# A change to a kernel

A Trainium2 kernel in raw Bass. Each change is traced through the code before it is run; then its result is given, and at the end why.

## The inputs

From the reference program:

~~~python
D_MODEL = 1024
BATCH = 1
SEQ = 256
DEPTH = 2
RMS_EPS = 1e-6
Q_BLOCK = 128
MLA_HEADS = 4
MLA_NOPE = 64
MLA_ROPE = 32
MLA_V = 64
MLA_Q_LORA = 256
MLA_KV_LORA = 128
MLA_WIDTH = MLA_HEADS * MLA_V
ROPE_THETA = 10000.0
GDN_HEADS = 4
GDN_DK = 128
GDN_DV = 128
GDN_CONV = 4
GDN_CHUNK = 64
GDN_WIDTH = GDN_HEADS * GDN_DV
MOBA_HEADS = 4
MOBA_DH = 64
MOBA_BLOCK = 256
MOBA_TOPK = 3
MOBA_WIDTH = MOBA_HEADS * MOBA_DH
T5_BUCKETS = 32
T5_MAX_DIST = 2048
MIX_WIDTH = MLA_WIDTH + GDN_WIDTH + MOBA_WIDTH
IN_SIZES = (
    MLA_Q_LORA, MLA_KV_LORA, MLA_ROPE, MLA_WIDTH,
    GDN_HEADS * GDN_DK, GDN_HEADS * GDN_DK, GDN_WIDTH, GDN_WIDTH,
    GDN_HEADS, GDN_HEADS,
    MOBA_WIDTH, MOBA_WIDTH, MOBA_WIDTH, MOBA_WIDTH,
)
IN_COLS = sum(IN_SIZES)
DEPTH_2 = 4
N_MIXERS = 3
PLE_DIM = 256
D_FF = 2816
EPS = 1e-6
HG_HEADS = 8
HG_DK = D_MODEL // HG_HEADS
HG_DV = D_MODEL // HG_HEADS
HG_CHUNK = 64
ML_HEADS = 4
ML_DQK = D_MODEL // 2 // ML_HEADS
ML_DV = D_MODEL // ML_HEADS
def setup_inputs(seed=0):
    out = dict(first_inputs(seed))
    for name, value in second_inputs(seed + 1).items():
        if name != "x":
            out[name + "_2"] = value
    return out
def setup_inputs(seed=0):
    import zlib
    import numpy as np
    out = dict(_drawn_inputs(seed))
    spreads = {}
    factors = {'norm_w': 3.719,
     'mla_q_norm': 8.0,
     'mla_kv_norm': 8.0,
     'gdn_norm_w': 6.54,
     'hg_lower_bounds_2': 2.766,
     'hg_g_norm_2': 4.325,
     'ml_norm_2': 7.71,
     'sw_q_norm_2': 8.0,
     'sw_k_norm_2': 8.0,
     'sw_sinks_2': 178.112}
    for name, (base, spread) in spreads.items():
        noise = np.random.default_rng([zlib.crc32(name.encode()), seed]).standard_normal(out[name].shape)
        drawn = base * np.exp(spread * noise) if base else spread * noise
        out[name] = __import__('jax').numpy.asarray(drawn.astype(out[name].dtype))
    for name, factor in factors.items():
        out[name] = (out[name] * factor).astype(out[name].dtype)
    return out
~~~

## The kernel

This version passes the check below. Parts that the changes do not touch are left out, as marked.

~~~python
import numpy as np
from contextlib import ExitStack
import concourse.bass as bass
from concourse import mybir
F32 = mybir.dt.float32
F32R = mybir.dt.float32r
ALU = mybir.AluOpType
ACT = mybir.ActivationFunctionType
AX = mybir.AxisListType
P = 128
S = 256
TT = S // P
D = 1024
KD = D // P
FF = 2816
FT = FF // P
CH = 1024
NS = 6
AHEAD = NS - 1
EPS = 1e-6
# ... lines 21 to 25 left out
    def up(self):
        self.n += 1
        return self.sem, 1
# ... lines 29 to 31 left out
    def made(self, back=0):
        return self.sem, max(self.n - back, 0)
    def at(self, value):
        return self.sem, value
class Kernel:
# ... lines 37 to 39 left out
        self.used = 0
# ... lines 41 to 54 left out
    def hi(self, act, c, i=0):
# ... lines 56 to 62 left out
    def lo(self, dve, c, i=0):
# ... lines 64 to 75 left out
    def products(self, pe, out, s, j0, width, rhs_hi, rhs_lo, first, last, start=None):
# ... lines 77 to 81 left out
    def rows(self, pe, out, s, j0, width, lhs_hi, lhs_lo, first, last, start=None):
# ... lines 83 to 87 left out
class Arena:
# ... lines 89 to 92 left out
        self.at, self.parts = 0, {}
    def __call__(self, name, width):
        if name not in self.parts:
            assert self.at + width <= self.size, (name, self.at + width)
            self.parts[name] = self.buf[:, self.at:self.at + width]
            self.at += width
        return self.parts[name]
def norm_to_x(k, gain):
    norm(k, gain)
# ... lines 102 to 104 left out
    def _(dve):
        dve.wait_ge(*k("rstd_ready").at(n))
        dve.wait_ge(*k("xn_lo_ready").made())
        dve.wait_ge(*k("square_ready").made())
        for m in range(KD):
            dve.scalar_tensor_tensor(out=k.x[:, m, :], in0=k.x[:, m, :], scalar=gain[:, m:m + 1],
                                     in1=k.rstd[:, :], op0=ALU.mult, op1=ALU.mult).then_inc(*k("x_ready").up())
    k.x_at = [k("x_ready").made(KD - 1 - m) for m in range(KD)]
# ... lines 113 to 119 stand in the diff
        act.wait_ge(*k.chunk_done.at(free or k.used))
# ... lines 121 to 132 stand in the diff
        for j in range(KD // 2):
            pool.wait_ge(*at[2 * j])
            pool.wait_ge(*at[2 * j + 1])
# ... lines 136 to 142 stand in the diff
    for m in range(KD):
        if m % 2 == 0:
            pe.wait_ge(*sq.made(KD // 2 - 1 - m // 2))
        for tt in range(TT):
            mm = pe.matmul(k.ps_sum[:, tt:tt + 1], k.xn[:, m, tt * P:(tt + 1) * P], k.ones[:, 0:1],
                           start=(m == 0 and tt == 0), stop=(m == KD - 1), skip_group_check=True)
    mm.then_inc(k("sum_sq_col").sem, 1)
def root_in(k, dve):
    n = k.norms
    dve.wait_ge(*k("sum_sq_col").at(n))
    dve.tensor_scalar(k.rcol[:, :], k.ps_sum[:, 0:TT], 1.0 / D, EPS, ALU.mult, ALU.add).then_inc(k("mean_sq_col").sem, 1)
# ... lines 154 to 170 left out
        mm = pe.matmul(k.ps_sum[:, tt * P:(tt + 1) * P], k.rspread[:, tt, :], k.ident, start=(tt == 0), stop=True,
                       skip_group_check=True)
# ... lines 173 to 178 left out
    block = k.block
    @block.tensor
    def _(pe):
        sum_squares(k, pe)
    @block.vector
    def _(dve):
        root_in(k, dve)
    @block.scalar
    def _(act):
        root(k, act)
    @block.vector
    def _(dve):
        spread_root(k, dve)
    @block.tensor
    def _(pe):
        rstd_rows(k, pe)
    @block.vector
    def _(dve):
        take_rstd(k, dve)
def ffn(k):
    block = k.block
    c0 = k.used
# ... lines 201 to 206 left out
    def tiles(eng, tile, last):
# ... lines 208 to 217 left out
    def _(pe):
# ... lines 219 to 246 left out
        tiles(pe, tile, lambda: down(FT - 1, c0 + 3 * FT - 1, 0))
    @block.scalar
    def _(act):
        def tile(t, i):
            g = at_g(t)
            k.hi(act, g + AHEAD, i)
            k.hi(act, g + 1 + AHEAD, i)
# ... lines 254 to 256 left out
            if t >= 2:
                act.wait_ge(*hr.at(b0 + t - 1 + 2 * i))
            act.activation(k.s[:, t % 2, :], k.ps_gu[t % 2][:, 0:S], ACT.Silu).then_inc(silu.sem, 1)
            if t >= 1:
# ... lines 261 to 267 stand in the diff
            g = at_g(t)
            k.lo(dve, g + AHEAD, i)
            k.lo(dve, g + 1 + AHEAD, i)
            if t == 0:
# ... lines 272 to 276 left out
            gu = k.ps_gu[t % 2][:, :].rearrange("p (n t) -> p n t", n=2)
# ... lines 278 to 281 left out
            dve.tensor_tensor(k.h[:, t % 2, :], k.s[:, t % 2, :], k.ps_gu[t % 2][:, S:2 * S], ALU.mult)\
               .then_inc(hr.sem, 1)
            if t >= 1:
                k.lo(dve, g + 2 + AHEAD, i)
# ... lines 286 to 295 stand in the diff
def residual(k, scale):
    xr = k("x_ready")
    @k.block.vector
    def _(dve):
        for j in range(KD // 2):
            if j < KD // 2 - 1:
                dve.wait_ge(*k("acc_bank_done").made(KD // 2 - 2 - j))
            else:
                dve.wait_ge(*k.chunk_done.at(k.used))
            dve.scalar_tensor_tensor(out=k.x[:, 2 * j:2 * j + 2, :], in0=k.ps_acc[:, j, :].rearrange("p (m t) -> p m t", m=2),
                                     scalar=scale, in1=k.x[:, 2 * j:2 * j + 2, :],
                                     op0=ALU.mult, op1=ALU.add).then_inc(*xr.up())
    k.x_at = [xr.made(KD // 2 - 1 - m // 2) for m in range(KD)]
def ple(k, layer):
    block = k.block
    c0 = k.used
    xr, ph, pl = k("x_ready"), k("p_hi_ready"), k("p_lo_ready")
    gate, prod = k("ple_gate_ready"), k("ple_gated")
# ... lines 314 to 319 left out
    def _(pool):
        pool.wait_ge(*k("p_loaded").made())
        pool.wait_ge(*k.chunk_done.at(c0))
        pool.tensor_copy(p_hi[:, :, :], k.p_all[:, layer, :, :]).then_inc(*ph.up())
        pool.wait_ge(*ph.made())
        pool.tensor_tensor(p_lo[:, :, :], k.p_all[:, layer, :, :], p_hi[:, :, :], ALU.subtract).then_inc(*pl.up())
    @block.tensor
    def _(pe):
        def gate_tile(m):
# ... lines 329 to 332 left out
            else:
                pe.wait_ge(*gate.at(g0 + m - 1))
# ... lines 335 to 345 left out
        for j in range(2):
            c = c0 + 2 + j
            k.wait_chunk(pe, c)
            for m in range(KD):
                mm = k.products(pe, k.ps_acc[:, m // 2, (m % 2) * S:(m % 2 + 1) * S], c % NS, m * P, P,
# ... lines 351 to 357 left out
    def _(act):
        for j in range(2):
            k.hi(act, c0 + j + AHEAD)
        root(k, act)
        for m in range(KD):
            if m >= 1:
                k.hi(act, c0 + 1 + m + AHEAD)
            act.wait_ge(*scaled.at(z0 + m + 1))
# ... lines 366 to 372 stand in the diff
            k.lo(dve, c0 + j + AHEAD)
        root_in(k, dve)
        spread_root(k, dve)
        take_rstd(k, dve)
        dve.wait_ge(*k("h_hi_ready").made())
        dve.wait_ge(*k("rstd_ready").at(k.norms))
        for m in range(KD):
# ... lines 380 to 386 stand in the diff
            if m >= 2:
                dve.wait_ge(*xr.at(x0 + m - 1))
            dve.tensor_tensor(k.h[:, m % 2, :], k.s[:, m % 2, :],
                              k.ps_acc[:, m // 2, (m % 2) * S:(m % 2 + 1) * S], ALU.mult).then_inc(*prod.up())
    @block.gpsimd
    def _(pool):
        for m in range(KD):
            pool.wait_ge(*prod.at(r0 + m + 1))
# ... lines 395 to 400 stand in the diff
        act.wait_ge(*k("logits_ready").made())
        act.dma_start(k.p_all[:, :, :, :], io["p"]).then_inc(*k("p_loaded").up_dma())
def setup(nc, ctx, io, n_chunks, n_vec, n_const=1):
    k = Kernel(nc, ctx, n_chunks)
    k.w_dram = io["w"]
    k.w_raw = k.sb("w_raw", [P, NS, CH])
# ... lines 407 to 409 left out
    k.xn = k.sb("xn", [P, KD, S])
    k.xn_hi = k.sb("xn_hi", [P, KD, S], F32R)
    k.xn_lo = k.sb("xn_lo", [P, KD, S], F32R)
# ... lines 413 to 416 left out
    k.xn_free = None
# ... lines 418 to 423 left out
    k.ones = k.sb("ones", [P, P])
# ... lines 425 to 427 left out
    k.t5 = k.sb("t5", [33, 4])
    k.ba = k.sb("ba", [P, 16])
    k.tiny = k.sb("tiny", [P, 16])
# ... lines 431 to 436 stand in the diff
    k.ps_sum = ctx.enter_context(nc.psum_tensor("ps_sum", [P, 2 * S], F32))
    k.ps_misc = ctx.enter_context(nc.psum_tensor("ps_misc", [P, 2 * S], F32))
    k.w_loaded = [k(f"w_loaded{s}") for s in range(NS)]
    k.w_hi_ready, k.w_lo_ready, k.chunk_done = k("w_hi_ready"), k("w_lo_ready"), k("chunk_done")
    k.gu_read = [k("product_read_act").made()] * 2
    k.side_read = [k("product_read_dve").made()] * 2
    k.block = ctx.enter_context(nc.Block())
    return k
def start(k, io):
    block = k.block
# ... lines 447 to 463 left out
    def _(pool):
        pool.memset(k.ones[:, :], 1.0).then_inc(*k("ones_ready").up())
    k.x_at = [k("x_loaded").made()] * KD
    @block.scalar
    def _(act):
        act.wait_ge(*k("gains_loaded").made())
def first_splits(k):
    block = k.block
    @block.scalar
    def _(act):
        for c in range(AHEAD):
            k.hi(act, c)
    @block.vector
    def _(dve):
        for c in range(AHEAD):
            k.lo(dve, c)
    @block.tensor
    def _(pe):
        pe.wait_ge(*k("ones_ready").made())
CONSTS = {}
# ... lines 484 to 488 left out
    at = sum(p.shape[1] for p in _parts)
# ... lines 490 to 524 left out
def con(k, name, a=0, b=None):
    lo, hi = CONSTS[name]
# ... lines 527 to 529 left out
def project(k, tiles, x_hi, x_lo, kt=KD, first=None, scaled=True, with_rstd=False, side=False):
    block, made, up = tools(k)
    c0 = k.used
# ... lines 533 to 540 left out
    def reads(engine, eng, split):
        for t, (who, rows, width, work) in enumerate(tiles):
# ... lines 543 to 556 left out
            if engine == "dve" and who == "mul":
                if rows:
                    for tt in range(TT):
                        ins = eng.tensor_scalar(work[:, tt, :], ps[:, tt * P:tt * P + width], k.rcol[:, tt:tt + 1],
                                                None, ALU.mult)
                else:
                    ins = eng.tensor_tensor(work, ps[:, 0:S], k.rstd[:, :], ALU.mult)
# ... lines 564 to 568 left out
            if who == engine:
                if scaled:
                    eng.wait_ge(*sc.at(s0 + order.index(t) + 1))
                else:
                    eng.wait_ge(*k.chunk_done.at(c0 + t + 1))
# ... lines 574 to 578 left out
    def _(act):
        reads("act", act, k.hi_for)
    @block.vector
    def _(dve):
        reads("dve", dve, k.lo_for)
# ... lines 584 to 589 left out
        for t, (who, rows, width, work) in enumerate(tiles):
# ... lines 591 to 609 left out
    n = len(tiles)
# ... lines 611 to 616 left out
    k.used += n
# ... lines 618 to 620 left out
def split_y(k):
    block, made, up = tools(k)
    xh, xl = k("xn_hi_ready"), k("xn_lo_ready")
    h0 = xh.n
# ... lines 625 to 639 stand in the diff
    split_y(k)
    def add(m):
        return lambda dve, ps: dve.tensor_tensor(k.x[:, m, :], k.x[:, m, :], ps[:, 0:S], ALU.add)
    k.x_at = project(k, [("dve", False, P, add(m)) for m in range(KD)], k.xn_hi, k.xn_lo, first=xn_parts(k),
                     scaled=False)
class Attention:
    def __init__(self, k, n, q, kk, v, scale, bias, gate, y0, slopes=None, sink=None):
        self.k, self.q, self.kk, self.v, self.scale, self.bias = k, q, kk, v, scale, bias
        self.gate, self.y0, self.slopes, self.sink = gate, y0, slopes, sink
        A, H = k.arena, 4
# ... lines 650 to 658 left out
        block, made, up = tools(self.k)
# ... lines 660 to 673 left out
    def weights(self):
        block, made, up = tools(self.k)
        for tq in range(2):
# ... lines 677 to 680 left out
            def _(dve):
                dve.wait_ge(*self.scores_at[tq])
                dve.wait_ge(*made("transposed"))
                if self.slopes is None:
                    dve.scalar_tensor_tensor(out=L, in0=ps[:, tq, :, 0:K], scalar=self.scale, in1=self.bias(tq),
                                             op0=ALU.mult, op1=ALU.add).then_inc(*up("logits_ready"))
                else:
                    for h in range(4):
                        ins = dve.scalar_tensor_tensor(out=L[:, h, :], in0=self.bias(tq), scalar=self.slopes[h],
                                                       in1=ps[:, tq, h, 0:K], op0=ALU.mult, op1=ALU.add)
                    ins.then_inc(*up("logits_ready"))
# ... lines 692 to 701 left out
            def _(act):
# ... lines 703 to 705 left out
                for h in range(4):
                    ins = act.activation(L[:, h, :], L[:, h, :], ACT.Exp, bias=neg[:, h:h + 1],
# ... lines 708 to 710 left out
    def values(self, fill=((), ())):
        k = self.k
        block, made, up = tools(k)
        H = 4
        pt0, pt1 = self.pt0, self.pt1
        for tq in range(2):
# ... lines 717 to 719 left out
            def _(dve):
                dve.wait_ge(*self.exp_at[tq])
                if self.sink is not None:
                    dve.tensor_tensor(total, total, es, ALU.add).then_inc(*up("row_sum_ready"))
# ... lines 724 to 759 left out
        def _(dve):
            dve.wait_ge(*made("transposed"))
            dve.tensor_copy(pt1, k.ps_misc[:, :].rearrange("p (h t) -> p h t", h=H)).then_inc(*up("misc_free"))
        @block.tensor
        def _(pe):
            pe.wait_ge(*made("y_ready"))
# ... lines 766 to 772 left out
            mm.then_inc(*up("heads_ready"))
        @block.vector
        def _(dve):
            dve.wait_ge(*made("heads_ready"))
            heads = k.ps_sum[:, :].rearrange("p (m t) -> p m t", m=2)
            y = k.xn[:, self.y0:self.y0 + 2, :]
            if self.gate is None:
                dve.tensor_copy(y, heads).then_inc(*up("y_ready"))
# ... lines 781 to 786 stand in the diff
    H = 4
    cq = A("cq", 3 * S).rearrange("p (m t) -> p m t", m=3)
    sq = A("sq", 3 * S).rearrange("p (m t) -> p m t", m=3)
    rs = A("rs", 2 * S)
# ... lines 791 to 794 left out
    gate = A("gate", 2 * S).rearrange("p (m t) -> p m t", m=2)
    cos, sin = con(k, "rope")[64:96, :], con(k, "rope")[96:128, :]
    project(k, [("mul", False, P, cq[:, m, :]) for m in range(3)], k.xn_hi, k.xn_lo, first=xn_parts(k), with_rstd=True)
    if meanwhile is not None:
        meanwhile()
    c0 = k.used
    @block.tensor
    def _(pe):
        s = c0 % NS
        k.wait_chunk(pe, c0)
# ... lines 805 to 815 left out
    def _(act):
        k.hi_for(act, c0)
        act.wait_ge(*made("product_read_dve"))
        act.activation(sq, cq, ACT.Square).then_inc(*up("square_ready"))
    @block.vector
    def _(dve):
        k.lo_for(dve, c0)
        dve.wait_ge(*k.chunk_done.at(c0 + 1))
# ... lines 824 to 829 left out
        dve.tensor_tensor(t1[64:96, 1, :], k.ps_acc[96:128, 0, 0:S], sin, ALU.mult).then_inc(*up("acc_read"))
        dve.wait_ge(*made("acc_read"))
        for h in range(H):
            ins = dve.tensor_tensor(kh[64:96, h, :], t1[64:96, 0, :], t1[64:96, 1, :], ALU.add)
        ins.then_inc(*up("rope_keys"))
    @block.tensor
    def _(pe):
        pe.wait_ge(*made("square_ready"))
# ... lines 838 to 842 left out
        mm.then_inc(*up("sum_sq_ready"))
# ... lines 844 to 852 left out
    def _(act):
        act.wait_ge(*made("latent_rstd"))
        act.activation(rs, rs, ACT.Sqrt).then_inc(*up("latent_rstd"))
    @block.vector
    def _(dve):
        dve.wait_ge(*made("latent_rstd"))
        for m in range(3):
            ins = dve.scalar_tensor_tensor(out=sq[:, m, :], in0=cq[:, m, :], scalar=vec[:, m:m + 1],
                                           in1=rs[:, (m // 2) * S:(m // 2 + 1) * S], op0=ALU.mult, op1=ALU.mult)
        ins.then_inc(*up("latent_ready"))
    @block.scalar
    def _(act):
        act.wait_ge(*made("latent_ready"))
        act.activation(k.lat_hi[:, :, :], sq, ACT.Copy).then_inc(*up("latent_hi_ready"))
    @block.vector
    def _(dve):
        dve.wait_ge(*made("latent_hi_ready"))
        dve.tensor_tensor(k.lat_lo[:, :, :], sq, k.lat_hi[:, :, :], ALU.subtract).then_inc(*up("latent_lo_ready"))
# ... lines 871 to 921 left out
    def _(act):
        act.wait_ge(*made("product_read_dve"))
        act.activation(gate, gate, ACT.Silu).then_inc(*up("gate_ready"))
    @block.tensor
    def _(pe):
        pe.wait_ge(*made("keys_ready"))
# ... lines 928 to 935 left out
    block, made, up = tools(k)
# ... lines 937 to 940 left out
    def _(dve):
        dve.memset(k.t5[32:33, :], 1.0).then_inc(*up("t5_one"))
        dve.wait_ge(*made("t5_one"))
        dve.wait_ge(*made("t5_table_loaded"))
        dve.tensor_copy(rep[0:33, :, :], k.t5[0:33, :].unsqueeze(2).to_broadcast([33, 4, P])).then_inc(*up("t5_rep"))
    @block.tensor
    def _(pe):
        pe.wait_ge(*made("t5_rep"))
        for h in range(4):
            mm = pe.matmul(k.ps_acc[:, h, :], rep[0:33, h, :], con(k, "t5_hot")[0:33, :], start=True, stop=True)
        mm.then_inc(*up("t5_rows"))
    @block.vector
    def _(dve):
        dve.wait_ge(*made("t5_rows"))
        dve.tensor_copy(row, k.ps_acc[:, :, :]).then_inc(*up("acc_read"))
# ... lines 956 to 963 left out
def moba_buffers(k):
    A = k.arena
    kz = A("moba_kz", 4 * S).rearrange("p (h t) -> p h t", h=4)
    @k.block.gpsimd
    def _(pool):
        pool.wait_ge(*k("heads_ready").made())
        pool.wait_ge(*k("y_ready").made())
        pool.memset(kz, 0.0).then_inc(*k("kz_zero").up())
    two = lambda name: A(name, 2 * S).rearrange("p (m t) -> p m t", m=2)
    return two("moba_q"), kz, two("moba_v"), two("moba_gate")
def moba(k, buffers, others):
    block, made, up = tools(k)
    H = 4
    q, kz, v, gate = buffers
# ... lines 978 to 983 left out
    def _(act):
        act.wait_ge(*made("kz_zero"))
# ... lines 986 to 988 left out
    def _(act):
        act.wait_ge(*made("product_read_dve"))
        act.activation(gate, gate, ACT.Silu).then_inc(*up("gate_ready"))
    @block.tensor
    def _(pe):
        pe.wait_ge(*made("product_read_act"))
        pe.wait_ge(*made("product_read_dve"))
    @block.vector
    def _(dve):
        dve.wait_ge(*made("t5_loaded"))
# ... lines 999 to 1006 left out
def gdn(k, vec):
    block, made, up = tools(k)
    A = k.arena
    H, TAPS, G = 4, 4, 8
# ... lines 1011 to 1014 left out
    sq = A("sq", 8 * S)
    rs = A("rs", 8 * S)
    acc_flat = k.s[:, :, :].rearrange("p b t -> p (b t)")
    conv_w, gain, a_log, dt_bias = vec[:, 0:48], vec[:, 48:49], vec[:, 49:53], vec[:, 53:57]
    c0 = k.used
# ... lines 1020 to 1025 left out
    def _(pool):
        pool.wait_ge(*made("y_ready"))
        pool.wait_ge(*made("heads_ready"))
        pool.memset(raw[:, :, 0:3], 0.0).then_inc(*up("conv_pad_ready"))
# ... lines 1030 to 1076 left out
    def _(act):
        act.wait_ge(*z_read)
        act.activation(z, z, ACT.Silu).then_inc(*up("gate_ready"))
# ... lines 1080 to 1099 left out
        act.activation(low, low, ACT.Ln, bias=1.0).then_inc(*up("gate_exp"))
    @block.vector
    def _(dve):
        dve.wait_ge(*made("gate_exp"))
        dve.scalar_tensor_tensor(out=g, in0=aa, scalar=0.0, in1=low, op0=ALU.max, op1=ALU.add).then_inc(*up("gate_step"))
        dve.wait_ge(*made("gate_step"))
        dve.scalar_tensor_tensor(out=view(g), in0=view(g), scalar=-1.0, in1=g8[:, 8, 0:4].unsqueeze(1).to_broadcast([P, 2, 4]),
                                 op0=ALU.mult, op1=ALU.mult).then_inc(*up("gate_step"))
    big = lambda name: A(name, G * P)
    four = lambda ap: ap.rearrange("p (n c) -> p n c", n=G)
    ET, LT, AT, T, U, Y = (big(n) for n in ("ET", "LT", "AT", "T", "U", "Y"))
    Lm = [big("Lm0"), big("Lm1")]
# ... lines 1112 to 1114 left out
    acc01, acc23 = k.ps_acc[:, 0:2, :], k.ps_acc[:, 2:4, :]
    grep, brep = Y, Lm[0]
    @block.vector
    def _(dve):
        dve.wait_ge(*made("gate_step"))
        dve.tensor_copy(four(grep), g.unsqueeze(2).to_broadcast([P, G, P]))
        dve.tensor_copy(four(brep), beta.unsqueeze(2).to_broadcast([P, G, P])).then_inc(*up("gates_spread"))
# ... lines 1122 to 1135 left out
    def _(dve):
# ... lines 1137 to 1139 left out
        for n in range(G):
            ins = dve.tensor_scalar(four(ET)[:, n, :], bank(acc01, n), gc[:, n:n + 1], 0.0, ALU.subtract, ALU.min)
# ... lines 1142 to 1144 left out
    def _(act):
        act.wait_ge(*made("decay_args"))
        act.activation(ET, ET, ACT.Exp)
        act.activation(ke_s, ke_s, ACT.Exp)
        act.activation(kb_s, gc, ACT.Exp)
        act.activation(acc_flat, acc_flat, ACT.Exp).then_inc(*up("decay_exp"))
    @block.vector
    def _(dve):
        dve.wait_ge(*made("decay_exp"))
        dve.tensor_tensor(four(ET), four(ET), con(k, "upper").unsqueeze(1).to_broadcast([P, G, P]), ALU.mult)
        dve.tensor_tensor(kb_s, kb_s, beta, ALU.mult).then_inc(*up("decay_ready"))
        dve.tensor_copy(LT, brow).then_inc(*up("acc_read"))
    conv(4, 8)
    @block.scalar
    def _(act):
        act.wait_ge(*made("conv_silu_ready"))
        act.activation(sq, qkv[:, 0:8, :].rearrange("p m t -> p (m t)"), ACT.Square).then_inc(*up("square_ready"))
    conv(8, 9)
    for half in range(2):
# ... lines 1164 to 1172 left out
    def _(dve):
        dve.wait_ge(*made("sum_sq_ready"))
        dve.tensor_scalar(rs, k.ps_acc[:, :, :].rearrange("p j c -> p (j c)"), 1e-6, None, ALU.add).then_inc(*up("acc_read"))
    conv(9, 10)
    @block.scalar
    def _(act):
        act.wait_ge(*made("acc_read"))
        act.activation(rs, rs, ACT.Ln).then_inc(*up("rs_step"))
        act.wait_ge(*made("rs_step"))
        act.activation(rs, rs, ACT.Exp, scale=-0.5).then_inc(*up("rs_step"))
# ... lines 1183 to 1224 left out
    def _(act):
        act.wait_ge(*made("k_turned"))
        for j in range(2):
            act.activation(kN[:, j * 4 * P:(j + 1) * 4 * P], gu[j], ACT.Copy).then_inc(*up("kN_ready"))
# ... lines 1229 to 1236 left out
    def _(act):
        act.wait_ge(*made("v_turned"))
        for j in range(2):
            act.activation(vN[:, j * 4 * P:(j + 1) * 4 * P], gu[j], ACT.Copy).then_inc(*up("vN_ready"))
            k.gu_read[j] = made("vN_ready")
# ... lines 1242 to 1287 left out
        def _(act):
            for g in range(2):
                act.wait_ge(*yr[g].made())
                act.activation(part(Y, g), acc01[:, g, :], ACT.Copy).then_inc(*ys[g].up())
# ... lines 1292 to 1342 left out
    def _(act):
        act.wait_ge(*made("U0_ready"))
        for j in range(2):
            act.activation(U0[:, j * 4 * P:(j + 1) * 4 * P], gu[j], ACT.Copy).then_inc(*up("U0_copied"))
        k.gu_read = [made("U0_copied")] * 2
    @block.vector
    def _(dve):
        dve.wait_ge(*made("W_ready"))
        dve.tensor_copy(WT, acc01[:, 0, :]).then_inc(*up("W_copied"))
    @block.tensor
    def _(pe):
        pe.wait_ge(*made("U0_copied"))
        for h in range(H):
            mm = pe.matmul(bank(acc01, 4 + h), h4(ke, h), four(U0)[:, h, :], start=(h == 0), stop=True, skip_group_check=True)
        mm.then_inc(*up("S_ready"))
    @block.scalar
    def _(act):
        act.wait_ge(*made("S_ready"))
        act.activation(ST, acc01[:, 1, :], ACT.Copy).then_inc(*up("S_copied"))
    @block.tensor
    def _(pe):
        pe.wait_ge(*made("S_copied"))
        pe.wait_ge(*made("W_copied"))
        for h in range(H):
            mm = pe.matmul(bank(acc01, h), h4(WT, h), h4(ST, h), start=(h == 0), stop=True, skip_group_check=True)
        mm.then_inc(*up("WS_ready"))
    @block.vector
    def _(dve):
        dve.wait_ge(*made("WS_ready"))
        dve.tensor_tensor(UN, U0[:, 4 * P:8 * P], acc01[:, 0, :], ALU.subtract).then_inc(*up("U_ready"))
    @block.tensor
    def _(pe):
        for h in range(H):
            out = acc23[:, h // 2, (h % 2) * S:(h % 2 + 1) * S]
            pe.matmul(out[:, 0:P], four(U0)[:, h, :], four(AT)[:, h, :], start=(h % 2 == 0), stop=True, skip_group_check=True)
            pe.matmul(out[:, P:S], h4(ST, h), h4(qg, h), start=False, stop=False, skip_group_check=True)
        pe.wait_ge(*made("U_ready"))
        for h in range(H):
# ... lines 1381 to 1425 stand in the diff
    K, N = w.shape
    return w.reshape(K // P, P, N // P, P).transpose(2, 1, 0, 3).reshape(N // P, P, -1)
def as_rows(w):
# ... lines 1429 to 1433 left out
    at = np.cumsum([0, 256, 128, 32, 256, 512, 512, 512, 512, 4, 4, 256, 256, 256, 256])
# ... lines 1435 to 1444 left out
def first_layer(k, v, meanwhile=None):
# ... lines 1446 to 1451 left out
    q, kz, val, gate = buffers
# ... lines 1453 to 1466 left out
def lower_bounds(k, raw):
    block, made, up = tools(k)
    L = k.lbw
# ... lines 1470 to 1473 left out
    def _(dve):
        dve.tensor_reduce(part(4), raw.rearrange("p (l m) -> p m l", l=4), AX.X, ALU.max).then_inc(*up("bounds_step"))
        dve.wait_ge(*made("bounds_step"))
        dve.tensor_tensor(e4.rearrange("p (l m) -> p l m", l=4), raw.rearrange("p (l m) -> p l m", l=4),
                          part(4).unsqueeze(1).to_broadcast([P, 4, KD]), ALU.subtract).then_inc(*up("bounds_step"))
    @block.scalar
    def _(act):
        act.wait_ge(*made("bounds_step"))
        act.activation(e4, e4, ACT.Exp).then_inc(*up("bounds_exp"))
# ... lines 1483 to 1494 left out
def hgrn(k, g_norm, lb):
    block, made, up = tools(k)
    A = k.arena
    H = 8
    q, kk, f = A("q", H * S), A("k", H * S), A("f", H * S)
    f2 = A("f2", H * S)
    v = A("v", 2 * H * P).rearrange("p (k c) -> p k c", k=2)
    gate = A("gate", H * S)
# ... lines 1503 to 1512 left out
    def _(act):
        act.wait_ge(*made("y_ready"))
        act.wait_ge(*made("acc_read"))
# ... lines 1516 to 1518 left out
    def _(dve):
        dve.wait_ge(*made("product_read_act"))
        if lb is not None:
            for h in range(H):
                dve.tensor_scalar(m(f, h), m(f, h), lb[1][:, h:h + 1], lb[0][:, h:h + 1], ALU.mult, ALU.add)
                ins = dve.tensor_scalar(m(kk, h), m(kk, h), lb[1][:, h:h + 1], None, ALU.mult)
# ... lines 1525 to 1530 left out
    HG = 4
# ... lines 1532 to 1534 left out
    at = 0
# ... lines 1536 to 1538 left out
    for lv in range(-1, LEVELS + 1):
        s = 0 if lv < 0 else 1 << lv
        for g in range(2):
            h0 = HG * g
# ... lines 1543 to 1562 left out
            def _(dve):
                dve.wait_ge(*sc.made())
                for tt in range(2):
                    src = bank(tt).rearrange("p (h t) -> p h t", h=HG)
                    dst = at0[:, h0:h0 + HG, 0:P] if tt == 0 else at1[:, h0:h0 + HG, :]
                    if lv < 0:
                        ins = dve.tensor_tensor(dst, src, ident, ALU.mult)
                    elif lv < LEVELS:
# ... lines 1571 to 1573 left out
                        ins = dve.copy_predicated(dst, mask, src)
                    elif tt == 0:
                        ins = dve.tensor_copy(at0[:, h0:h0 + HG, P:S], src)
                ins.then_inc(*cp.up())
# ... lines 1578 to 1581 left out
                def _(dve):
                    dve.tensor_tensor(q[:, n], q[:, n], f[:, n], ALU.mult).then_inc(*dq.up())
                @block.gpsimd
                def _(pool):
                    pool.wait_ge(*sc.made())
                    pool.memset(k.tiny[:, g:g + 1], 0.0).then_inc(*dk.up())
            elif lv < LEVELS:
# ... lines 1589 to 1604 left out
                def _(pool):
# ... lines 1606 to 1609 left out
                    pool.tensor_tensor(blocks(kk)[:, :, 0, :], blocks(kk)[:, :, 0, :], second, ALU.mult).then_inc(*dk.up())
            q_done[g], k_done[g] = dq.made(), dk.made()
    @block.tensor
    def _(pe):
        pe.wait_ge(*cp.made())
        for h in range(H):
            out = k.ps_acc[:, h // 2, (h % 2) * S:(h % 2 + 1) * S]
# ... lines 1617 to 1632 stand in the diff
    block, made, up = tools(k)
    @block.vector
    def _(dve):
        dve.wait_ge(*made("y_ready"))
        dve.wait_ge(*made("end_of_mixer"))
        dve.tensor_copy(k.tiny[:, 15:16], k.xn[:, 7, 0:1]).then_inc(*up("end_of_mixer"))
        dve.wait_ge(*made("end_of_mixer"))
        dve.tensor_copy(k.tiny[:, 14:15], k.xn[:, 7, 0:1]).then_inc(*up("acc_read"))
def mlstm(k, b_if, norm_g):
    block, made, up = tools(k)
    A = k.arena
    H, G = 4, 8
# ... lines 1645 to 1647 left out
    gate = A("gate", KD * S)
    rows = A("rows", 2 * G * P)
    r, mrow, em, den = (A(n, H * S) for n in ("r", "mrow", "em", "den"))
# ... lines 1651 to 1656 left out
    def _(act):
        act.wait_ge(*made("y_ready"))
        act.wait_ge(*made("acc_read"))
# ... lines 1660 to 1667 left out
    def _(dve):
        dve.wait_ge(*made("product_read_dve"))
        dve.tensor_tensor(gates[:, 0:2, :], gates[:, 0:2, :], b_if.unsqueeze(1).to_broadcast([P, 2, 8]), ALU.add)\
           .then_inc(*up("gate_step"))
    @block.scalar
    def _(act):
        act.wait_ge(*made("gate_step"))
        act.activation(raw, raw, ACT.Tanh, scale=1.0 / CAP).then_inc(*up("gate_exp"))
# ... lines 1676 to 1684 left out
    def _(act):
        act.wait_ge(*made("gate_step"))
        act.activation(lsm, low, ACT.Exp).then_inc(*up("gate_exp"))
        act.wait_ge(*made("gate_exp"))
        act.activation(lsm, lsm, ACT.Ln, bias=1.0).then_inc(*up("gate_exp"))
# ... lines 1690 to 1722 left out
    def _(act):
        act.wait_ge(*made("gate_rows_ready"))
        act.activation(r, k.ps_acc[:, 0:2, :].rearrange("p j c -> p (j c)"), ACT.Copy).then_inc(*up("r_ready"))
    @block.vector
    def _(dve):
# ... lines 1728 to 1730 left out
        for h in range(H):
            ins = dve.tensor_tensor_scan(m(mrow, h), m(r, h), m(r, h), 0.0, ALU.max, ALU.max)
# ... lines 1733 to 1736 left out
        for h in range(H):
            dve.tensor_scalar(m(w0, h), m(mrow, h), rc[:, h:h + 1], 0.0, ALU.subtract, ALU.max)
            ins = dve.tensor_scalar(mp(w1, h), m(mrow, h)[:, P:S], rc[:, 4 + h:5 + h], 0.0, ALU.subtract, ALU.max)
        ins.then_inc(*up("decay_args"))
    @block.scalar
    def _(act):
        act.wait_ge(*made("decay_args"))
        act.activation(w0, w0, ACT.Exp, scale=-1.0)
        act.activation(w1, w1, ACT.Exp, scale=-1.0)
        act.activation(em, em, ACT.Exp).then_inc(*up("decay_exp"))
    @block.vector
    def _(dve):
# ... lines 1749 to 1751 left out
        for d in (diag0, diag1):
            ins = dve.tensor_tensor(d, d, upper.unsqueeze(1).to_broadcast([P, H, P]), ALU.mult)
# ... lines 1754 to 1777 left out
    def _(pe):
# ... lines 1779 to 1791 left out
        mm.then_inc(*up("heads_ready"))
    @block.scalar
    def _(act):
        act.wait_ge(*made("den_ready"))
        for j in range(2):
            act.activation(den[:, j * 2 * S:(j + 1) * 2 * S], k.ps_gu[j][:, :], ACT.Abs).then_inc(*up("den_abs"))
        act.wait_ge(*made("heads_ready"))
        act.activation(rows, k.ps_acc[:, :, :].rearrange("p j c -> p (j c)"), ACT.Square).then_inc(*up("square_ready"))
    @block.vector
    def _(dve):
        dve.wait_ge(*made("den_abs"))
        dve.tensor_tensor(den, den, em, ALU.max).then_inc(*up("den_step"))
        dve.wait_ge(*made("den_step"))
        dve.scalar_tensor_tensor(out=den, in0=den, scalar=EPS, in1=den, op0=ALU.mult, op1=ALU.mult).then_inc(*up("den_step"))
    @block.tensor
    def _(pe):
        pe.wait_ge(*made("square_ready"))
# ... lines 1809 to 1813 left out
        mm.then_inc(*up("sum_sq_ready"))
    @block.vector
    def _(dve):
        dve.wait_ge(*made("sum_sq_ready"))
        dve.wait_ge(*made("den_step"))
        for j in range(2):
            dve.scalar_tensor_tensor(out=den[:, j * 2 * S:(j + 1) * 2 * S], in0=k.ps_gu[j][:, :], scalar=1.0 / 256,
                                     in1=den[:, j * 2 * S:(j + 1) * 2 * S], op0=ALU.mult, op1=ALU.add)\
               .then_inc(*up("head_sums_read"))
    k.gu_read = [made("head_sums_read")] * 2
    @block.scalar
    def _(act):
        act.wait_ge(*made("head_sums_read"))
        act.activation(den, den, ACT.Ln).then_inc(*up("rs_step"))
        act.wait_ge(*made("rs_step"))
        act.activation(den, den, ACT.Exp, scale=-0.5).then_inc(*up("rs_step"))
    @block.vector
# ... lines 1831 to 1842 stand in the diff
    A = k.arena
    q = A("q", 10 * S).rearrange("p (m t) -> p m t", m=10)
    sq = A("sq", 10 * S).rearrange("p (m t) -> p m t", m=10)
    rs = A("rs", 10 * S).rearrange("p (m t) -> p m t", m=10)
# ... lines 1847 to 1849 left out
    def _(pool):
        pool.wait_ge(*made("y_ready"))
        pool.wait_ge(*made("acc_read"))
        pool.memset(kz, 0.0).then_inc(*up("kz_zero"))
    @block.scalar
    def _(act):
        act.wait_ge(*made("y_ready"))
        act.wait_ge(*made("acc_read"))
    project(k, [("mul", False, P, q[:, m, :]) for m in range(10)], k.xn_hi, k.xn_lo, first=xn_parts(k), with_rstd=True)
# ... lines 1859 to 1861 left out
    def _(act):
        act.wait_ge(*made("product_read_dve"))
        act.activation(sq, q, ACT.Square).then_inc(*up("square_ready"))
    sums = lambda m: (k.ps_acc[:, m // 2, :] if m < 8 else k.ps_misc[:, :])[:, (m % 2) * S:(m % 2 + 1) * S]
    @block.tensor
    def _(pe):
        pe.wait_ge(*made("square_ready"))
# ... lines 1869 to 1873 left out
        mm.then_inc(*up("sum_sq_ready"))
    @block.vector
    def _(dve):
        dve.wait_ge(*made("sum_sq_ready"))
        dve.tensor_scalar(rs[:, 0:8, :].rearrange("p m t -> p (m t)"), k.ps_acc[:, :, :].rearrange("p j c -> p (j c)"),
                          1.0 / 64, EPS, ALU.mult, ALU.add).then_inc(*up("acc_read"))
# ... lines 1880 to 1882 left out
    def _(act):
        act.wait_ge(*made("misc_free"))
        act.activation(rs, rs, ACT.Ln).then_inc(*up("rs_step"))
        act.wait_ge(*made("rs_step"))
        act.activation(rs, rs, ACT.Exp, scale=-0.5).then_inc(*up("rs_step"))
    @block.vector
    def _(dve):
        dve.wait_ge(*made("rs_step"))
# ... lines 1891 to 1920 left out
def ple_chunks(w_gate, w_proj):
    gate = as_columns(w_gate)
# ... lines 1923 to 1934 left out
    def _(sp):
        sp.wait_ge(*k("x_ready").made())
        sp.dma_start(out, k.x[:, :, :]).then_inc(*k("stored").up_dma())
        sp.wait_ge(*k("stored").made())
VEC_FIRST, VEC_SECOND = 68, 4 * KD
N_VEC = 2 * VEC_FIRST + KD + 4 * VEC_SECOND + 4 * KD + 2 + (8 + KD) + (2 + 16)
def build(nc, io, out, n_chunks):
    with ExitStack() as ctx:
# ... lines 1943 to 1945 left out
        at = [0]
# ... lines 1947 to 1956 left out
        for layer in range(4):
            gain = lambda n: gains[layer][:, n * KD:(n + 1) * KD]
# ... lines 1959 to 2025 left out
~~~

## The check

Each version is built for the chip and then run in the instruction-level simulator with its race detector on. The run must end, and the outputs must be finite and agree with the reference within bounds. A version can fail by a data race, a semaphore race, a deadlock, NaN or inf, wrong values, a read of memory that it has not written, or a refusal by the build. The simulator fills memory that was never written with NaN and refuses most reads of bytes that still belong to an earlier tile. The race detector takes semaphore waits and drains, with what follows from them, as order. Queue order serves between TensorE's matmuls and transposes, except in the row-tile case below; on another engine it does not order a compute instruction's write after an earlier compute instruction's read, whatever the distance. It also counts as data races, when nothing orders them, two engines on one PSUM bank and 32-partition quadrant, reads included; two matmuls from different row tiles of one tiling mode into one bank and quadrant; and two Pool instructions in which different Q7 cores both read or both write the same 16 partitions, the cores being counted from each operand's start partition. A wait on an engine's compute instruction covers its earlier compute instructions. Most reads of SBUF or PSUM bytes last written under another tensor's name are refused, padding included.

## Change 1, to the kernel above

~~~diff
--- before.py
+++ after.py
@@ -113,7 +113,7 @@
 def norm(k, gain):
     block = k.block
     xh, xl, sq = k("xn_hi_ready"), k("xn_lo_ready"), k("square_ready")
-    h0, free, at = xh.n, k.xn_free, k.x_at
+    h0, free, at, late = xh.n, k.xn_free, k.x_at, k.late
     hi, lo, x = k.xn_hi, k.xn_lo, k.x
     @block.scalar
     def _(act):
@@ -121,12 +121,16 @@
         for m in range(KD):
             act.wait_ge(*at[m])
             act.activation(hi[:, m, :], x[:, m, :], ACT.Copy, scale=gain[:, m:m + 1]).then_inc(*xh.up())
+        if late is not None:
+            k.hi(act, late)
     @block.vector
     def _(dve):
         for m in range(KD):
             dve.wait_ge(*xh.at(h0 + m + 1))
             dve.scalar_tensor_tensor(out=lo[:, m, :], in0=x[:, m, :], scalar=gain[:, m:m + 1], in1=hi[:, m, :],
                                      op0=ALU.mult, op1=ALU.subtract).then_inc(*xl.up())
+        if late is not None:
+            k.lo(dve, late)
     k.xn_at = [xl.made(KD - 1 - m) for m in range(KD)]
     @block.gpsimd
     def _(pool):
@@ -136,7 +140,7 @@
             pair = x[:, 2 * j:2 * j + 2, :]
             pool.tensor_tensor(k.xn[:, 2 * j:2 * j + 2, :], pair, pair, ALU.mult).then_inc(*sq.up())
     k.norms += 1
-    k.xn_free = None
+    k.xn_free = k.late = None
 def sum_squares(k, pe):
     n, sq = k.norms, k("square_ready")
     pe.wait_ge(*k("misc_free").made())
@@ -261,7 +265,7 @@
                 k.hi(act, g + 2 + AHEAD, i)
             act.wait_ge(*hr.at(b0 + t + 1 + 2 * i))
             act.activation(k.h_hi[:, t % 2, :], k.h[:, t % 2, :], ACT.Copy).then_inc(hh.sem, 1)
-        tiles(act, tile, lambda: k.hi(act, c0 + 3 * FT - 1 + AHEAD))
+        tiles(act, tile, lambda: None)
     @block.vector
     def _(dve):
         def tile(t, i):
@@ -286,10 +290,11 @@
             dve.wait_ge(*hh.at(b0 + t + 1 + 2 * i))
             dve.tensor_tensor(k.h_lo[:, t % 2, :], k.h[:, t % 2, :], k.h_hi[:, t % 2, :], ALU.subtract)\
                .then_inc(hl.sem, 1)
-        tiles(dve, tile, lambda: k.lo(dve, c0 + 3 * FT - 1 + AHEAD))
+        tiles(dve, tile, lambda: None)
     for s in (silu, hr, hh, hl, sc):
         s.n += FT
     k("acc_bank_done").n += KD // 2 - 1
+    k.late = k.used - 1 + AHEAD
     k.xn_free = k.used - 2
     k.used += 3 * FT
     residual(k, 0.5)
@@ -366,7 +371,6 @@
             if m >= 2:
                 act.wait_ge(*prod.at(r0 + m - 1))
             act.activation(k.s[:, m % 2, :], k.ps_gu[m % 2][:, 0:S], ACT.Sigmoid).then_inc(*gate.up())
-        k.hi(act, c0 + 1 + KD + AHEAD)
     @block.vector
     def _(dve):
         for j in range(2):
@@ -380,7 +384,8 @@
             out = k.ps_gu[m % 2][:, 0:S]
             dve.wait_ge(*k.chunk_done.at(gc(m) + 1))
             dve.tensor_tensor(out, out, k.rstd[:, :], ALU.mult).then_inc(*scaled.up())
-            k.lo(dve, c0 + 2 + m + AHEAD)
+            if m >= 1:
+                k.lo(dve, c0 + 1 + m + AHEAD)
             dve.wait_ge(*gate.at(g0 + m + 1))
             if m == 0:
                 dve.wait_ge(*k.chunk_done.at(c0 + 4))
@@ -395,6 +400,7 @@
             pool.tensor_tensor(k.x[:, m, :], k.x[:, m, :], k.h[:, m % 2, :], ALU.add).then_inc(*xr.up())
     k.x_at = [xr.made(KD - 1 - m) for m in range(KD)]
     k.used += 2 + KD
+    k.late = k.used - 1 + AHEAD
 def load_p(k, io):
     @k.block.scalar
     def _(act):
@@ -431,6 +437,8 @@
     k.lbw = k.sb("bounds", [P, 8 * KD])
     k.arena = Arena(k.sb("arena", [P, ARENA]), ARENA)
     k.bank = k.side_bank = 0
+    k.y_at = {}
+    k.late = None
     ps = [ctx.enter_context(nc.psum_tensor(f"ps_gu{i}", [P, 2 * S], F32)) for i in range(2)]
     k.ps_gu = ps
     k.ps_acc = ctx.enter_context(nc.psum_tensor("ps_acc", [P, 4, 2 * S], F32))
@@ -625,15 +633,15 @@
     @block.scalar
     def _(act):
         act.wait_ge(*k.chunk_done.at(k.used))
-        act.wait_ge(*made("y_ready"))
         for j in range(KD // 2):
+            act.wait_ge(*k.y_at[j])
             act.activation(k.xn_hi[:, 2 * j:2 * j + 2, :], k.xn[:, 2 * j:2 * j + 2, :], ACT.Copy).then_inc(*xh.up())
-    @block.gpsimd
-    def _(pool):
+    @block.vector
+    def _(dve):
         for j in range(KD // 2):
-            pool.wait_ge(*xh.at(h0 + j + 1))
-            pool.tensor_tensor(k.xn_lo[:, 2 * j:2 * j + 2, :], k.xn[:, 2 * j:2 * j + 2, :],
-                               k.xn_hi[:, 2 * j:2 * j + 2, :], ALU.subtract).then_inc(*xl.up())
+            dve.wait_ge(*xh.at(h0 + j + 1))
+            dve.tensor_tensor(k.xn_lo[:, 2 * j:2 * j + 2, :], k.xn[:, 2 * j:2 * j + 2, :],
+                              k.xn_hi[:, 2 * j:2 * j + 2, :], ALU.subtract).then_inc(*xl.up())
     k.xn_at = [xl.made(KD // 2 - 1 - m // 2) for m in range(KD)]
 def project_out(k):
     block, made, up = tools(k)
@@ -781,6 +789,7 @@
             else:
                 dve.wait_ge(*made("gate_ready"))
                 dve.tensor_tensor(y, heads, self.gate, ALU.mult).then_inc(*up("y_ready"))
+        k.y_at[self.y0 // 2] = made("y_ready")
 def mla(k, vec, others, meanwhile=None):
     block, made, up = tools(k)
     A = k.arena
@@ -1381,45 +1390,56 @@
             out = acc23[:, h // 2, (h % 2) * S:(h % 2 + 1) * S]
             mm = pe.matmul(out[:, P:S], h4(UN, h), four(AT)[:, 4 + h, :], start=False, stop=True, skip_group_check=True)
         mm.then_inc(*up("heads_ready"))
-    out = acc23.rearrange("p j c -> p (j c)")
-    head_norm(k, out, [acc01[:, 0, :], acc01[:, 1, :]], Y, Lm[1], gain, z.rearrange("p m t -> p (m t)"), 2, H, P)
+    bank_of = lambda t: lambda j: t[:, j * 2 * S:(j + 1) * 2 * S]
+    head_norm(k, [acc23[:, 0, :], acc23[:, 1, :]], [made("heads_ready")] * 2, [acc01[:, 0, :], acc01[:, 1, :]],
+              bank_of(Y), bank_of(Lm[1]), gain, bank_of(z.rearrange("p m t -> p (m t)")), 2, P)
     @block.vector
     def _(dve):
         dve.wait_ge(*made("y_ready"))
         dve.tensor_copy(k.tiny[:, 0:1], k.xn[:, 2, 0:1]).then_inc(*up("acc_read"))
-def head_norm(k, out, sums, sq, rs, gain, gate, y0, tiles, width):
+def head_norm(k, outs, outs_at, sums, sq, rs, gain, gate, y0, width):
     block, made, up = tools(k)
-    half = lambda t, j: t[:, j * 2 * S:(j + 1) * 2 * S]
-    @block.scalar
-    def _(act):
-        act.wait_ge(*made("heads_ready"))
-        act.activation(sq, out, ACT.Square).then_inc(*up("square_ready"))
-    @block.tensor
-    def _(pe):
-        pe.wait_ge(*made("square_ready"))
-        pe.wait_ge(*made("head_sums_read"))
-        for m in range(tiles):
-            mm = pe.matmul(sums[m // 2][:, (m % 2) * S:(m % 2 + 1) * S], k.ones[:, :], sq[:, m * S:(m + 1) * S],
-                           start=(m % 2 == 0), stop=True, skip_group_check=True)
-        mm.then_inc(*up("sum_sq_ready"))
-    @block.vector
-    def _(dve):
-        dve.wait_ge(*made("sum_sq_ready"))
-        for j in range(2):
-            dve.tensor_scalar(half(rs, j), sums[j], 1.0 / width, EPS, ALU.mult, ALU.add).then_inc(*up("head_sums_read"))
-    @block.scalar
-    def _(act):
-        act.wait_ge(*made("head_sums_read"))
-        act.activation(rs, rs, ACT.Ln).then_inc(*up("rs_step"))
-        act.wait_ge(*made("rs_step"))
-        act.activation(rs, rs, ACT.Exp, scale=-0.5).then_inc(*up("rs_step"))
-    @block.vector
-    def _(dve):
-        dve.wait_ge(*made("rs_step"))
-        dve.tensor_tensor(rs, rs, out, ALU.mult).then_inc(*up("norm_step"))
-        dve.wait_ge(*made("norm_step"))
-        dve.scalar_tensor_tensor(out=k.xn[:, y0:y0 + tiles, :].rearrange("p m t -> p (m t)"), in0=rs, scalar=gain,
-                                 in1=gate, op0=ALU.mult, op1=ALU.mult).then_inc(*up("y_ready"))
+    n = len(outs)
+    sqs, sm, rd, rt, nm, y = (k(name) for name in ("square_ready", "sum_sq_ready", "head_sums_read", "rs_step",
+                                                   "norm_step", "y_ready"))
+    sq0, sm0, rd0, rt0, nm0 = sqs.n, sm.n, rd.n, rt.n, nm.n
+    @block.scalar
+    def _(act):
+        for j in range(n):
+            act.wait_ge(*outs_at[j])
+            act.activation(sq(j), outs[j], ACT.Square).then_inc(*sqs.up())
+    @block.tensor
+    def _(pe):
+        for j in range(n):
+            pe.wait_ge(*sqs.at(sq0 + j + 1))
+            pe.wait_ge(*rd.at(rd0 + j - 1 if j >= 2 else rd0))
+            for m in range(2):
+                mm = pe.matmul(sums[j % 2][:, m * S:(m + 1) * S], k.ones[:, :], sq(j)[:, m * S:(m + 1) * S],
+                               start=(m == 0), stop=True, skip_group_check=True)
+            mm.then_inc(*sm.up())
+    @block.vector
+    def _(dve):
+        for j in range(n):
+            dve.wait_ge(*sm.at(sm0 + j + 1))
+            dve.tensor_scalar(rs(j), sums[j % 2], 1.0 / width, EPS, ALU.mult, ALU.add).then_inc(*rd.up())
+    @block.scalar
+    def _(act):
+        for j in range(n):
+            act.wait_ge(*rd.at(rd0 + j + 1))
+            act.activation(rs(j), rs(j), ACT.Ln).then_inc(*rt.up())
+        for j in range(n):
+            act.wait_ge(*rt.at(rt0 + j + 1))
+            act.activation(rs(j), rs(j), ACT.Exp, scale=-0.5).then_inc(*rt.up())
+    @block.vector
+    def _(dve):
+        for j in range(n):
+            dve.wait_ge(*rt.at(rt0 + n + j + 1))
+            dve.tensor_tensor(rs(j), rs(j), outs[j], ALU.mult).then_inc(*nm.up())
+            dve.wait_ge(*nm.at(nm0 + j + 1))
+            pair = k.xn[:, y0 + 2 * j:y0 + 2 * j + 2, :].rearrange("p m t -> p (m t)")
+            dve.scalar_tensor_tensor(out=pair, in0=rs(j), scalar=gain, in1=gate(j), op0=ALU.mult, op1=ALU.mult)\
+               .then_inc(*y.up())
+            k.y_at[y0 // 2 + j] = y.made()
 def widths(w, *parts):
     return np.concatenate([w[:, a:b] for a, b in parts], 1)
 def as_columns(w):
@@ -1617,16 +1637,13 @@
             pe.matmul(out, v[:, 0, h * P:(h + 1) * P], at0[:, h, :], start=(h % 2 == 0), stop=True, skip_group_check=True)
             mm = pe.matmul(out[:, P:S], v[:, 1, h * P:(h + 1) * P], at1[:, h, :], start=False, stop=True,
                            skip_group_check=True)
-        mm.then_inc(*up("heads_ready"))
-    @block.tensor
-    def _(pe):
+            if h % 2:
+                mm.then_inc(*up("heads_ready"))
         pe.wait_ge(*k.gu_read[0])
         pe.wait_ge(*k.gu_read[1])
-    for g in range(2):
-        out = k.ps_acc[:, 2 * g:2 * g + 2, :].rearrange("p j c -> p (j c)")
-        head_norm(k, out, [k.ps_gu[0][:, :], k.ps_gu[1][:, :]], q[:, g * HG * S:(g + 1) * HG * S],
-                  kk[:, g * HG * S:(g + 1) * HG * S], g_norm,
-                  gate[:, g * HG * S:(g + 1) * HG * S], HG * g, HG, P)
+    bank_of = lambda t: lambda j: t[:, j * 2 * S:(j + 1) * 2 * S]
+    head_norm(k, [k.ps_acc[:, j, :] for j in range(4)], [k("heads_ready").made(3 - j) for j in range(4)],
+              [k.ps_gu[0][:, :], k.ps_gu[1][:, :]], bank_of(q), bank_of(kk), g_norm, bank_of(gate), 0, P)
     k.gu_read = [made("head_sums_read")] * 2
     end_mixer(k)
 def end_mixer(k):
@@ -1831,12 +1848,14 @@
     def _(dve):
         dve.wait_ge(*made("rs_step"))
         for j in range(KD):
-            ins = dve.scalar_tensor_tensor(out=k.xn[:, j, :], in0=k.ps_acc[:, j // 2, (j % 2) * S:(j % 2 + 1) * S],
-                                           scalar=norm_g[:, j:j + 1], in1=m(den, j // 2), op0=ALU.mult, op1=ALU.mult)
-        ins.then_inc(*up("norm_step"))
-        dve.wait_ge(*made("norm_step"))
-        flat = k.xn[:, :, :].rearrange("p m t -> p (m t)")
-        dve.tensor_tensor(flat, flat, gate, ALU.mult).then_inc(*up("y_ready"))
+            dve.scalar_tensor_tensor(out=k.xn[:, j, :], in0=k.ps_acc[:, j // 2, (j % 2) * S:(j % 2 + 1) * S],
+                                     scalar=norm_g[:, j:j + 1], in1=m(den, j // 2), op0=ALU.mult, op1=ALU.mult)\
+               .then_inc(*up("norm_step"))
+            if j % 2:
+                dve.wait_ge(*made("norm_step"))
+                pair = k.xn[:, j - 1:j + 1, :].rearrange("p m t -> p (m t)")
+                dve.tensor_tensor(pair, pair, gate[:, (j - 1) * S:(j + 1) * S], ALU.mult).then_inc(*up("y_ready"))
+                k.y_at[j // 2] = made("y_ready")
     end_mixer(k)
 def swa(k, gains, sinks):
     block, made, up = tools(k)
~~~

### Trace

1. The hunks, in order.
- `norm`: copies `k.late`; if set, adds `k.hi(act, late)` and `k.lo(dve, late)` after the eight splits, then clears it. Touches w_raw, the split weights, w_hi_ready, w_lo_ready.
- `ffn`: the two final split lambdas become `lambda: None`; `k.late` is set before `k.used += 3 * FT`.
- `ple`: the last `k.hi` goes; DVE's `k.lo` starts at m=1; `k.late` is set after `k.used += 2 + KD`.
- `setup`: `k.y_at`, `k.late` start.
- `split_y`: per-pair y waits; xn_lo moves from Pool to DVE.
- `Attention.values`: records `y_at`.
- `head_norm`, its gdn and hgrn calls: per-bank pipeline over ps_acc, the sum banks, xn.
- `mlstm`: per-pair gating of xn.

2. ple's chunk coverage. Before, ACT split c0+5 and c0+6 (j=0,1), then `c0 + 1 + m + AHEAD` for m=1..7, c0+7..c0+13, and lastly `c0 + 1 + KD + AHEAD` = c0+14. DVE split c0+7..c0+14 at m=0..7. After: DVE has m=1..7, `c0 + 1 + m + AHEAD`, c0+7..c0+13, and the last is left to `late`. With `k.used += 2 + KD` run first, `late = (c0+10) - 1 + 5 = c0+14`. That is the removed chunk, so this handover is exact.

3. ffn's chunk coverage. The removed calls were `k.hi(act, c0 + 3 * FT - 1 + AHEAD)` and the same with `k.lo`: with FT=22, c0+66-1+5 = c0+70. The new lines read in sequence:
`k.late = k.used - 1 + AHEAD`
`k.xn_free = k.used - 2`
`k.used += 3 * FT`.
`c0 = k.used` stood at the top, and no printed ffn line changes `k.used` before these. So late = c0-1+5 = c0+4, not c0+70. Does another call split c0+70? The removed calls were the ones for it, and the next stage's printed pattern (ple: c0' + AHEAD, with c0' = c0+66) begins at c0+71. Nothing printed names c0+70.

4. Does the smaller number still reach the right bytes? Slots are `c % NS`, NS=6, and 66 = 11*6, so c0+4 and c0+70 share a slot. A copy for c0+4 therefore moves that slot of w_raw into that slot of the split buffers, and adds one to w_hi_ready or w_lo_ready as the removed call did. Counts and addresses can agree, so neither a hang nor an obviously wrong slot follows. What differs is the waits formed from c.

5. Which waits matter? The body of `hi` and `lo` is left out; the printed names are `k.w_loaded = [k(f"w_loaded{s}") for s in range(NS)]`, one counter per slot, and `k.hi(act, c, i)` takes the chunk number as its only means of knowing which load to await. For c0+70 the slot's counter must be eleven loads further than for c0+4. The load of c0+4 finished before ffn's early trips used it, so a wait derived from c0+4 passes at once. The DMA of chunk c0+70 into w_raw is then not awaited by ACT before its read, nor by DVE before its own.

6. Is that DMA ordered in another way? In norm, `act.wait_ge(*at[m])` follows residual, whose last pair waits `chunk_done.at(k.used)` with the advanced value c0+66. This covers TensorE's reads of chunk c0+64, the slot's previous occupant, so the overwrite of the split buffers is closed against those reads. It says only that TensorE finished old chunks; it does not say that a later load landed. Waits on other slots' counters do not help either: those made so far are for loads before chunk c0+70's, and the Trainium skill states that DMAs on one queue or engine are not completed in order and that the full completion semaphore is what orders them. The read of w_raw stays unordered with the DMA write.

7. The old `k.xn_free = k.used - 2` uses the same unadvanced value. Is that harmless? norm's ACT write of xn_hi[m] also waits `at[m]`, given by residual after `acc_bank_done` in TensorE's final down product or after the last chunk. The gate and up matmuls precede that on TensorE, so those reads are covered. The early value hurts nothing there and cannot excuse `late`.

8. split_y. ACT waits `chunk_done.at(k.used)`, then `y_at[j]`. In the first layer pair 0 comes from y0=0, gdn sets `y_at[1]`, `y_at[2]` (y0=2, n=2), and a further Attention can set 3; the y0 values in other calls are left out. DVE's xn_lo waits xh j+1, which follows ACT's chunk_done wait, so older reads of xn_lo are finished. DVE reading SBUF is legal. Closed on the printed lines.

9. head_norm with n=4 (hgrn). Sum bank for j=0,1 waits rd0; j=2 waits rd0+1, j=3 waits rd0+2, the reads that free banks 0 and 1. ACT's Ln increments reach rt0+4, Exp j increments to rt0+4+j+1; DVE waits exactly that. Squares read ps_acc bank j after `heads_ready.made(3 - j)`, the increment on h=1,3,5,7; TensorE is then in bank j+1. With n=2 (gdn) both waits name the last heads_ready, and acc01's earlier readers were awaited through U_ready and S_copied. No collision found.

10. mlstm: norm_step rises on each j; at j=1,3,5,7 the wait takes the newest value, covering both writes of the pair before the in-place gating. `y_at[0..3]` follow in order. Closed.

11. Weighing. The pipeline hunks close; the riskiest of them, sum-bank reuse at j=2, is held by `rd0 + j - 1`. The fault is `k.late` computed from the unadvanced `k.used`: the norm after an ffn splits the slot under chunk c0+4's number, so w_raw is read without waiting for chunk c0+70's DMA. A detector that accepts only semaphore order for this pair should report it before any value is compared; wrong values come second. The unseen body of `hi` and `lo` is the remaining doubt. Forecast: a data race.

Verdict before the run: it fails with a data race (chance of passing: 13 in 100).

### Result

The version failed with a data race.

~~~text
RaceCondition: Single-core race (core 0)
READ(w_raw) without proper synchronization with prior op WRITE(w_raw) that updates w_loaded0 to 416, but this READ only waited on w_loaded0 >= 400. The prior op is SDMA packets on HWDGE queue of SP (qSPDynamicHW) engines 0,1,2,3,4,5,6,7,8,9,10,11,12,13,14,15 (#154 on engine 0).
Prior Instruction I-78 :  SP DMACopy out=[dt.float32@w_raw_set:[[6144, 128], [1, 1024]], R64[SP_bcreg0_lo:SP_bcreg0_hi]] in=[dt.float32@in_w_dram_set:R[SP_tmp_76][[1024, 128], [1, 1024]], R64[SP_bcreg0_lo:SP_bcreg0_hi]] queue=qSPDynamicHW mode=Copy oob_is_err=True cce_op=AluOpType.bypass single_packet=False ant_dge_precooked=True  update:S[w_loaded0]+=16
Current Instruction I-6685 : ACT Activation wait:S[chunk_done]>=79 out=[dt.float32r@w_hi_set:[[6144, 128], [1, 1024]]] in=[dt.float32@w_raw_set:[[6144, 128], [1, 1024]], 0, 1, 0] func=ActivationFunctionType.Copy  update:S[w_hi_ready]++1
~~~

## Trying a fix

Step 5 found this. With `c0` = 80, `late` is 84, and the printed `chunk_done` >= 79 likely guards its slot. Chunk 150, `c0` + 70, is slot 0's 26th load: 416. The 400 covers only chunk 144. `k.late` must be computed after `k.used += 3 * FT`.

~~~diff
--- before.py
+++ after.py
@@ -295,7 +295,7 @@
         s.n += FT
     k("acc_bank_done").n += KD // 2 - 1
-    k.late = k.used - 1 + AHEAD
     k.xn_free = k.used - 2
     k.used += 3 * FT
+    k.late = k.used - 1 + AHEAD
     residual(k, 0.5)
 def residual(k, scale):
~~~

`late` becomes `c0` + 70, so `norm` splits exactly the chunk whose split `ffn` gave up, and both engines should wait for its own load. `ple` already uses this order. The slot's last reader, chunk `c0` + 64, is done before `residual` finishes, so no deadlock is expected. No buffer or count changes. The remaining risk is a second fault in the later per-bank `head_norm` or `y_at` code, which the first stop may have hidden. Chance of passing: 82 in 100.

The patched version passed the check.

The run bears out the moved line: the race is gone and no second fault is reported. It tests neither the `head_norm` nor the `y_at` hunk alone, and the patched version was not run on a chip. The patch cures the fault and gives up no part of the change. `k.xn_free = k.used - 2` still reads the unadvanced counter, as it did before the change; by step 7 the waits on `at[m]` cover those reads. That `chunk_done` guards the slot was a guess at the left-out `hi`.

## Why change 1 failed

A read of `w_raw` is ordered behind the load that fills its slot by a wait for that load's own full completion count, made by the reading engine or by an instruction that the read is ordered after; a wait for an older load's count does not order it. The Trainium skill's DMA page gives the rule, and a chip is exposed too: stale weights could be split (not run). Before the change, `k.hi(act, c0 + 3 * FT - 1 + AHEAD)` and its `k.lo` twin counted from the `c0` taken at the top of `ffn`, so they named the right chunk.

The trace in hindsight. Steps 3 and 5 decided it: the number is taken before the counter advances, and the wait follows that number, eleven loads short (66 / 6). Step 6 rightly found no other order.

Step 5, "its only means of knowing which load to await", is false as worded: the signature also has `i`; the late call merely leaves it at 0.
Step 9, "TensorE is then in bank j+1", fails at j=3: `ps_acc` has banks 0 to 3, and the last increment ends that loop.

Step 5's waits rested on the unseen `hi`, which the message and the pass now support. Step 7's use of `acc_bank_done` and step 8's sources of pairs 0 and 3 rest on left-out lines.

To carry over. When a deferred weight split takes its chunk number from a running counter, check on which side of the counter's advance the number is taken. A number that lands in the same ring slot can keep addresses and counts right while its wait names an older load.
